# A change to a kernel

A Trainium2 kernel in Tile. Each change is traced through the code before it is run; then its result is given, and at the end why.

## The inputs

From the reference program:

~~~python
D_MODEL = 1024
BATCH = 1
SEQ = 2048
DEPTH = 1
DEC_BATCH = 8
DEC_SEQ = 8
PAST_LEN = 2048
PAGE_SIZE = 128
D_MIX = D_MODEL
A_WIDTH = D_MIX // 2
A_GROUPS = 4
A_GROUP_DIM = A_WIDTH // A_GROUPS
CHUNK = 128
B_WIDTH = D_MIX - A_WIDTH
B_HEADS = 8
B_HEAD_DIM = B_WIDTH // B_HEADS
ROT_DIM = B_HEAD_DIM // 4
ROPE_THETA = 500000.0
DILATED_CONFIGS = ((128, 1), (512, 4), (2048, 16))
WIN_MAX = 2048
MAX_DIL = 16
BAND = 128
EPS = 1e-6
IN_COLS = 3 * A_WIDTH + 4 * B_WIDTH
kernel_name = "hymba_gmlp_dilated_attn_step"
_drawn_inputs = setup_inputs
def setup_inputs(seed: int = 0) -> dict:
    key = jax.random.key(seed)
    ks = jax.random.split(key, 16)
    w_buf = min(WIN_MAX, PAST_LEN)
    nrm = jax.random.normal
    f32 = jnp.float32
    return {
        "x_prompt": nrm(ks[0], (BATCH, SEQ, D_MODEL), f32),
        "x_sample": nrm(ks[1], (DEC_BATCH, DEC_SEQ, D_MODEL), f32),
        "cache_k_win": nrm(ks[2], (DEC_BATCH, w_buf, B_HEADS, B_HEAD_DIM), f32),
        "cache_v_win": nrm(ks[3], (DEC_BATCH, w_buf, B_HEADS, B_HEAD_DIM), f32),
        "norm_g": 1.0 + 0.1 * nrm(ks[4], (D_MODEL,), f32),
        "w_in": nrm(ks[5], (D_MODEL, IN_COLS), f32) * D_MODEL ** -0.5,
        "ln_v_g": 1.0 + 0.1 * nrm(ks[6], (A_WIDTH,), f32),
        "ln_v_b": 0.1 * nrm(ks[7], (A_WIDTH,), f32),
        "w_spatial": 0.5 * nrm(ks[8], (A_GROUPS, CHUNK, CHUNK), f32) * CHUNK ** -0.5,
        "b_spatial": 1.0 + 0.1 * nrm(ks[9], (A_GROUPS, CHUNK), f32),
        "gn_a": 1.0 + 0.1 * nrm(ks[10], (A_WIDTH,), f32),
        "gn_b": 1.0 + 0.1 * nrm(ks[11], (B_WIDTH,), f32),
        "w_out": nrm(ks[12], (D_MIX, D_MODEL), f32) * D_MIX ** -0.5,
        "final_g": 1.0 + 0.1 * nrm(ks[13], (D_MODEL,), f32),
    }
def setup_inputs(seed=0):
    import zlib
    import numpy as np
    out = dict(_drawn_inputs(seed))
    spreads = {}
    factors = {}
    for name, (base, spread) in spreads.items():
        noise = np.random.default_rng([zlib.crc32(name.encode()), seed]).standard_normal(out[name].shape)
        drawn = base * np.exp(spread * noise) if base else spread * noise
        out[name] = __import__('jax').numpy.asarray(drawn.astype(out[name].dtype))
    for name, factor in factors.items():
        out[name] = (out[name] * factor).astype(out[name].dtype)
    return out
~~~

## The kernel

This version passes the check below. Parts that the changes do not touch are left out, as marked.

~~~python
import numpy as np
import concourse.bass as bass
import concourse.tile as tile
import concourse.bacc as bacc
from concourse import mybir
from concourse.bass_utils import run_bass_kernel_spmd
import concourse._compat as _compat
def _quiet(msg, *args, **kwargs):
    pass
_compat.warn_once_per_call_stack = _quiet
_compat.log.warn_once_per_call_stack = _quiet
dt = mybir.dt
F32, F32R, F16, BF16, I32 = dt.float32, dt.float32r, dt.float16, dt.bfloat16, dt.int32
AF = mybir.ActivationFunctionType
ALU = mybir.AluOpType
AX = mybir.AxisListType
PSUM = bass.MemoryType.PSUM
DRAM = bass.MemoryType.DRAM
P = 128
D = 1024
S = 2048
NT = S // P
H = 8
E = 64
W = 512
DB = 8
T = 8
PAST = 2048
EPS = 1e-6
GC = 0.044715
GS = 0.7978845608028654
NEG = -1e30
LN1024 = 6.931471805599453
VW = 2 * E + 1
XB = 4
HB = 4
CB = 1
PF = 2
XSC = 1024.0
EN = {'p': 'gpsimd', 'd': 'vector'}
E1N = 'pp'
E0N = 'pp'
DN = 'dp'
DL = 2
NS0 = 3
SLOT = 15
CHN = 1
PACE = (0, 1, 0)
GAP = 0
HQ = None
HK = ('g', 'q')
HV = ('g', 'k')
BH = ((0, ('w', 'q')), (1, ('r', 0)), (5, ('r', 1)))
PFIRST = 1
PNEXT = (1, 2)
WSC = 8192.0
MXB = 2
SPRI = 0
QS = (1, 1, 0, 0, 0)
NG = 2
GL = 5
NE = -8
WPRI = 0
KB = 2
SMB = 5
PB = 4
PTB = 10
DVELO = ()
VL = 3
TC = 600.0
PRE = 24000.0
LAG1 = 6
LAG3 = 100
SCHED = dict(schedule_with_timeline_sim=True)
# ... lines 75 to 79 left out
NK = 11
G = 2 * T * 4
def f32(ap):
    return ap.bitcast(F32)
class Filler:
    def __init__(self, gen, rate=1.0):
        self.gen = gen
        self.rate = rate
        self.owed = 0.0
        self.done = False
    def pull(self, cost):
        self.owed += cost * self.rate
        while self.owed > 0 and not self.done:
            try:
                self.owed -= next(self.gen)
            except StopIteration:
                self.done = True
    def drain(self):
        self.pull(1e12)
def kernel_body(tc, a):
    nc = tc.nc
    pe, act, dve, pool, sp = nc.tensor, nc.scalar, nc.vector, nc.gpsimd, nc.sync
    VQ, OQ, XQ, LQ, YQ = ((sp, act, pool)[i] for i in QS)
    cons = tc.alloc_tile_pool(name="cons", bufs=1)
    dram = tc.alloc_tile_pool(name="dram", bufs=1, space=DRAM)
    common = tc.alloc_tile_pool(name="common", bufs=3)
    wp = tc.alloc_tile_pool(name="wp", bufs=6)
    psP = tc.alloc_tile_pool(name="psP", bufs=2, space=PSUM)
    psT = tc.alloc_tile_pool(name="psT", bufs=2, space=PSUM)
    def const(pool_, name, shape, src, dtype=F32):
        t = pool_.tile(shape, dtype, name=name, bufs=1)
        sp.dma_start(t, src)
        return t
    ng = const(cons, "ng", [P, 8], a["ng"])
    powers = cons.tile([P, 2, 2], F32, name="powers")
    dve.memset(powers[:, 0], -0.5)
    dve.memset(powers[:, 1], 0.5)
    ones = cons.tile([P, P], F32, name="ones")
    dve.memset(ones, 1.0)
    ssa = cons.tile([P, NT + 1], F32, name="ssa")
    qsc = cons.tile([P, 3], F32, name="qsc")
    qsi = cons.tile([P, 5], F32, name="qsi")
    gc = cons.tile([P, 2], F32, name="gc")
    xd = dram.tile([NT, P, 16, P], F16, name="xd")
    xsd = dram.tile([P, 8, P], F16, name="xsd")
    qd = dram.tile([S, 4, 2 * P], F16, name="qd")
    kd = dram.tile([S, H, 3 * E], F16, name="kd")
    vd = dram.tile([4, S, 2 * VW], F16, name="vd")
    vd1 = dram.tile([S, 4, 2 * VW], F16, name="vd1")
    vsd = dram.tile([64, W], F32, name="vsd")
    hd = dram.tile([S + 64, W], F32, name="hd")
    brd = dram.tile([12, S, 2 * (E + 2)], F32, name="brd")
    def rsqrt(out, src, n):
        pool.tensor_tensor(out, src, powers[:out.shape[0], 0, 0:n], op=ALU.pow)
    def keep(i, token):
        tc.stamp_issue_order_token(i.ins, token)
        tc_last[0] = i.ins
    tc_last = [None]
    tc_prod = [None]
# ... lines 139 to 141 left out
    AFTER = mybir.DependencyInfo(mybir.DependencyClass.NoSync, mybir.DependencyReason.DATA)
    MM = 216.0
    def hold(ii, key):
        if key is not None:
            tc.add_manual_dep(ii.ins, small[key].name, AFTER, reason="behind a chain that others wait for")
    def pace(ii, what):
        if tc_prod[0] is not None and PACE[what]:
            tc.add_manual_dep(ii.ins, tc_prod[0].name, AFTER, reason="not ahead of its place among the products")
    def load_weights(src, gcol, name, ring=None, dves=(), pool_=wp, out_raws=None, held=None):
        sc = cons.tile([P, 6], F32, name=f"ws_{name}")
        gs = cons.tile([P, 2, 8], F32, name=f"wg_{name}")
        out = [None, None, sc]
        raws = out_raws if out_raws is not None else []
        def steps():
            for k in range(8):
                raw = ring(k) if ring else common.tile([P, W], F32, name="raw", tag="stg", bufs=8)
                raws.append(raw)
                pace(sp.dma_start(raw, src[k * P:(k + 1) * P]), 0)
                junk = common.tile([P, W], BF16, name="junk", tag="junk", bufs=2)
                if k in dves:
                    hold(dve.tensor_tensor_reduce(junk, raw, raw, 1.0, 0.0, op0=ALU.mult, op1=ALU.add,
                                                  accum_out=gs[:, 0, k:k + 1]), held)
                else:
                    pace(act.activation(junk, raw, AF.Square, accum_out=gs[:, 0, k:k + 1]), 1)
                yield 0.0
            dve.tensor_tensor(gs[:, 1], gcol, gcol, op=ALU.mult)
            dve.tensor_tensor(gs[:, 0], gs[:, 0], gs[:, 1], op=ALU.mult)
            dve.tensor_reduce(sc[:, 2:3], gs[:, 0], axis=AX.X, op=ALU.add)
            ps = psT.tile([P, W], F32, name="ps_w", tag="T")
            small["w", name] = pe.matmul(ps[:, 0:1], ones, sc[:, 2:3], start=True, stop=True).ins
            dve.tensor_scalar(sc[:, 3:4], ps[:, 0:1], 1e-30, None, op0=ALU.max)
            dve.tensor_scalar(sc.bitcast(I32)[:, 4:5], sc.bitcast(I32)[:, 3:4], 1, 0x7F800000,
                              op0=ALU.logical_shift_right, op1=ALU.bitwise_and)
            dve.tensor_scalar(sc[:, 1:2], sc[:, 4:5], 2.0 ** 63, None, op0=ALU.mult)
            dve.reciprocal(sc[:, 5:6], sc[:, 1:2])
            small["g", name] = dve.tensor_scalar(gs[:, 1], gcol, sc[:, 5:6], WSC, op0=ALU.mult, op1=ALU.mult).ins
            dve.tensor_scalar(sc[:, 0:1], sc[:, 1:2], 1.0 / (WSC * XSC), None, op0=ALU.mult)
            lo = out[1] = pool_.tile([P, 8, W], F16, name=f"wl_{name}", tag="w")
            hi = out[0] = pool_.tile([P, 8, W], F16, name=f"wh_{name}", tag="w")
            for k in range(8):
                ii = act.activation(hi[:, k], raws[k], AF.Copy, scale=gs[:, 1, k:k + 1])
                if k >= CHN:
                    hold(ii, ("lo", name, k - CHN))
                small["lo", name, k] = dve.scalar_tensor_tensor(lo[:, k], raws[k], gs[:, 1, k:k + 1], hi[:, k],
                                                                op0=ALU.mult, op1=ALU.subtract).ins
                yield 0.0
        return out, steps()
    def load_xT(t):
        xt = []
        for g in range(2):
            x = ph1.tile([P, 4, P], F32, name="xt", tag="x", bufs=XB)
            sp.dma_start(x, a["xT"][t][:, 4 * g:4 * g + 4])
            xt.append(x)
        return xt
    def parts(xh, t):
        if t < NT:
            return [(xh[:, k], xh[:, 8 + k]) for k in range(8)]
        return [(xh[:, k], None) for k in range(8)]
    def load_parts(t):
        xh = common.tile([P, 16, P], F16, name="xh", tag="xh", bufs=HB)
        if t < NT:
            XQ.dma_start(xh, xd[t])
        else:
            sp.dma_start(xh[:, 0:8], xsd)
        return parts(xh, t)
    def split_half(xh, x, rb, t, g, e1, e2):
        c = slice(4 * g, 4 * g + 4)
        n = P if t < NT else 64
        e1.tensor_tensor(x, x, rb[:, None, 0:n].to_broadcast([P, 4, n]), op=ALU.mult)
        hi, lo = (xh[:, c], xh[:, 8 + 4 * g:12 + 4 * g]) if t < NT else (xh[:, c, 0:64], xh[:, c, 64:128])
        act.activation(hi, x, AF.Copy)
        e2.tensor_tensor(lo, x, hi, op=ALU.subtract)
        if g == 1:
            sp.dma_start(xd[t] if t < NT else xsd, xh if t < NT else xh[:, 0:8])
    def product(hT, w, out, step=4):
        hi, lo = w[:2]
        n = 0
        for k, (hh, hl) in enumerate(hT):
            ops = [(hh, hi), (hh, lo)] + ([(hl, hi)] if hl is not None else [])
            for i, (l, r) in enumerate(ops):
                ii = pe.matmul(out, l, r[:, k], start=(k == 0 and i == 0), stop=(k == 7 and i == len(ops) - 1))
                if behind:
                    tc.add_manual_dep(ii.ins, behind.pop().name, AFTER, reason="products spread over the sample attention")
                tc_prod[0] = ii.ins
                if ticks[0] is not None:
                    ticks[0]()
                n += 1
                if n == step:
                    yield n * MM
                    n = 0
        yield n * MM
    def fold(ps, pool_, tag):
        z = pool_.tile([64, W], F32, name="z", tag=tag, bufs={"stg": 8, "g": MXB}.get(tag, 2))
        act.activation(z, ps[64:128], AF.Copy)
        dve.tensor_add(z, ps[0:64], z)
        return z
    c2 = tc.alloc_tile_pool(name="c2", bufs=1)
    mx_ = tc.alloc_tile_pool(name="mx", bufs=1)
    ph1 = tc.alloc_tile_pool(name="ph1", bufs=2)
    sam = tc.alloc_tile_pool(name="sam", bufs=2)
    samk = tc.alloc_tile_pool(name="samk", bufs=2, side="right")
    psA = tc.alloc_tile_pool(name="psA", bufs=1, space=PSUM)
    psR = tc.alloc_tile_pool(name="psR", bufs=2, space=PSUM)
    w_in = a["w_in"]
    ringed = []
    def wring(k):
        if k % 2 == 0:
            pool_, tag = ((samk, "kr"), (sam, "vr"))[k == 6]
            ringed.append(pool_.tile([P, 2, W], F32, name="raw", tag=tag, bufs=3))
        return ringed[-1][:, k % 2]
    x0 = sam.tile([P, 8, 64], F32, name="xt", tag="vr", bufs=3)
    sp.dma_start(x0, a["xsT"])
    x0 = [x0[:, 0:4], x0[:, 4:8]]
    ident = const(cons, "ident", [P, P], a["c_ident"])
    wq_raw = []
    wq, wq_s = load_weights(w_in[:, 3 * W:4 * W], ng, "q", None, (1, 3, 5, 7), out_raws=wq_raw)
    wk, wk_s = load_weights(w_in[:, 4 * W:5 * W], ng, "k", wring, (1, 3, 5, 7), held=HK)
    wv, wv_s = load_weights(w_in[:, 5 * W:6 * W], ng, "v", None, (1, 3, 5, 7), held=HV)
    WS = {0: wq, 1: wk, 2: wv}
    def power_scale(i):
        dve.tensor_scalar(qsi[:, i:i + 1], WS[i][2][:, 1:2], 1.0 / 512.0, None, op0=ALU.mult)
        dve.reciprocal(qsc[:, i:i + 1], qsi[:, i:i + 1])
    def rope(qk, cos, sin, rows):
        v = qk.rearrange("p (n e) -> p n e", e=E)[:, :, 0:16]
        n = v.shape[1]
        ta = ph1.tile([P, 16, 16], F32, name="ropa", tag="ropa", bufs=1)
        tb = ph1.tile([P, 16, 16], F32, name="ropb", tag="ropb", bufs=1)
        dve.tensor_tensor(ta[:rows, :n], v, cos[:, None, :].to_broadcast([rows, n, 16]), op=ALU.mult)
        dve.tensor_tensor(tb[:rows, :n], v, sin[:, None, :].to_broadcast([rows, n, 16]), op=ALU.mult)
        dve.tensor_add(v[:, :, 0:8], ta[:rows, :n, 0:8], tb[:rows, :n, 8:16])
        dve.tensor_add(v[:, :, 8:16], ta[:rows, :n, 8:16], tb[:rows, :n, 0:8])
    def row_scale(t, x):
        n = P if t < NT else 64
        sq = [ph1.tile([P, 4, P], F32, name="sq", tag="sq") for _ in range(2)]
        for s_, x_ in zip(sq, x):
            small["sq", t] = act.activation(s_[:, :, :n], x_, AF.Square).ins
        a_, b_ = (s_[:, :, :n] for s_ in sq)
        pool.tensor_tensor(a_, a_, b_, op=ALU.add)
        dve.tensor_add(b_[:, 0:2], a_[:, 0:2], a_[:, 2:4])
        dve.tensor_add(b_[:, 0], b_[:, 0], b_[:, 1])
        ps = psR.tile([P, W], F32, name="ps_r", tag="R")
        small["r", t] = pe.matmul(ps[:n, 0:1], b_[:, 0], ones[:, 0:1], start=True, stop=True).ins
        ss = ph1.tile([P, 2], F32, name="ss", tag="ss")
        dve.tensor_scalar(ss[:n, 0:1], ps[:n, 0:1], 1.0 / (D * XSC * XSC), EPS / (XSC * XSC), op0=ALU.mult, op1=ALU.add)
        rsqrt(ss[:n, 1:2], ss[:n, 0:1], 1)
        if t in (0, NT):
            rstd[t] = cons.tile([P, 1], F32, name=f"rstd{t}")[:n]
            dve.tensor_scalar(rstd[t], ss[:n, 1:2], 1.0 / XSC, None, op0=ALU.mult)
        dg = ph1.tile([P, P], F32, name="dg", tag="dg")
        dve.tensor_scalar(dg[:n, 0:n], ident[:n, 0:n], ss[:n, 1:2], None, op0=ALU.mult)
        ps = psR.tile([P, W], F32, name="ps_d", tag="R")
        small["d", t] = pe.matmul(ps[:, 0:n], ones[:n], dg[:n, 0:n], start=True, stop=True).ins
        rb = ph1.tile([P, P], F32, name="rb", tag="rb")
        act.activation(rb[:, 0:n], ps[:, 0:n], AF.Copy)
        return rb
    QK, VT, rstd = {}, {}, {}
    def rearr(dst, t):
        return dst.rearrange("(r a) h c -> a r (h c)", r=16)[8 * t:8 * t + 8]
    def after(t, i, ps, rs=None, held=None):
        rows = P if t < NT else 64
        if rs is None:
            rs = WS[i][2][:rows, 0:1]
        elif t == NT:
            ps = ps[:rows]
        if t == NT and i:
            ps = fold(ps, ph1, "vt")
        if i < 2:
            if i == 0:
                QK[t] = ph1.tile([P, 2 * W], F32, name="qk", tag="qk", bufs=3)
            qk = QK[t][:rows, i * W:(i + 1) * W]
            hold(act.activation(qk, ps[:rows], AF.Copy, scale=rs), held)
            if t == NT:
                rope(qk, srop[:, 0], srop[:, 1], rows)
                sample_operands(qk, i)
                if i:
                    sp.dma_start(a["k_new"], qk)
                return
            rope(qk, ropc[:, t], rops[:, t], rows)
            if i:
                sp.dma_start(a["k_win"][t * P:(t + 1) * P], qk)
            return
        vt = VT[t] = ph1.tile([P, W], F32, name="vt", tag="vt")
        act.activation(vt[:rows], ps[:rows], AF.Copy, scale=rs)
        if t == NT:
            sp.dma_start(vsd, vt[:rows])
            sp.dma_start(a["v_new"], vt[:rows])
            return
        sp.dma_start(a["v_win"][t * P:(t + 1) * P], vt)
    def halves(t, i):
        if i < 2:
            qk = QK[t][:, i * W:(i + 1) * W]
            q3 = qk.rearrange("p (h e) -> p h e", h=H)
            s = qsc[:, i:i + 1]
            if i == 0:
                st = ph1.tile([P, H, P], F16, name="q16", tag="q16")
                act.activation(st[:, :, 0:E], q3, AF.Copy, scale=s)
                dve.scalar_tensor_tensor(st[:, :, E:P], q3, s, st[:, :, 0:E], op0=ALU.mult, op1=ALU.subtract)
                sp.dma_start(qd[t * P:(t + 1) * P].rearrange("s g c -> s (g c)"), st.rearrange("p h c -> p (h c)"))
            else:
                st = ph1.tile([P, H, 3, E], F16, name="k16", tag="k16", bufs=KB)
                act.activation(st[:, :, 0:3:2], q3[:, :, None, :].to_broadcast([P, H, 2, E]), AF.Copy, scale=s)
                dve.scalar_tensor_tensor(st[:, :, 1], q3, s, st[:, :, 0], op0=ALU.mult, op1=ALU.subtract)
                sp.dma_start(rearr(kd, t), st.rearrange("p h x c -> p (h x c)"))
            return
        r0 = t * P
        vt = VT[t]
        vs = ph1.tile([P, H, VW], F16, name="vs", tag="vs")
        v3 = vt.rearrange("p (h e) -> p h e", h=H)
        act.activation(vs[:, :, 0:E], v3, AF.Copy, scale=qsc[:, 2:3])
        dve.memset(vs[:, :, E:E + 1], 1.0)
        dve.scalar_tensor_tensor(vs[:, :, E + 1:VW], v3, qsc[:, 2:3], vs[:, :, 0:E],
                                 op0=ALU.mult, op1=ALU.subtract)
        sp.dma_start(vd[:, r0:r0 + P].rearrange("g s x -> s g x"), vs.rearrange("p (g h) x -> p g (h x)", g=4))
        sp.dma_start(vd1[r0:r0 + P].rearrange("(r a) g x -> a r (g x)", a=8), vs.rearrange("p h x -> p (h x)"))
    ck, cv = a["cache_k"], a["cache_v"]
    opd = dram.tile([3, P, W], F32, name="opd")
    ops = {}
    def operand(pool_, i, load=False):
        o = ops[i] = pool_.tile([P, DB, 4, 2 * T] if i == 0 else [P, 4, P], F32, name=("qbd", "ktn")[i], bufs=1)
        flat = o.rearrange("p b j t -> p (b j t)") if i == 0 else o.rearrange("p j k -> p (j k)")
        if load:
            sp.dma_start(flat, opd[i])
        else:
            dve.memset(o, 0.0)
        return o, lambda: sp.dma_start(opd[i], flat)
    ott = cons.tile([P, 4, DB * T], F32, name="ott")
    def sample_operands(qk, i):
        ps = psT.tile([P, 4, DB * T], F32, name="ps_n", tag="T")
        for j in range(4):
            pe.transpose(ps[:, j], qk[:, j * P:(j + 1) * P], ident[:64, :64])
        o, store = operand(sam, i)
        if i:
# ... lines 374 to 380 left out
    NC = 5
    def cache_rows(c, b, g):
        if g < 4:
            return c[b].rearrange("(p r) c -> p (r c)", r=16)[:, 2 * g * W:(2 * g + 2) * W]
        first = c[b, PAST - 4 * P + 8:PAST - 4 * P + 9, 0:1]
        return bass.AP(tensor=c.tensor, offset=first.offset, ap=[[16 * W, 32], [2 * W, 4], [1, 2 * W]])
    done = []
    def pull_sample(fill, c, lag):
        with tc.high_priority(offset=SPRI):
            fill.pull(c)
        behind.clear()
        if len(done) > lag:
            behind.append(done[-1 - lag])
    class Sample:
        def __init__(self, sam, samk, pso, step):
            self.sam, self.samk, self.step = sam, samk, step
            self.mask = const(samk, "smask", [P, 10 + DB, T], a["c_smask"])
            self.ps = pso.tile([P, W], F32, name="ps_q", bufs=1)
            self.po = pso.tile([P, 4, 2 * T], F32, name="ps_o", bufs=1)
            self.raws = {"kr": {}, "vr": {}}
        def load(self, c, key, u):
            if u is None or u in self.raws[key]:
                return
            pool_ = self.samk if key == "kr" else self.sam
            r = self.raws[key][u] = pool_.tile([P, 2, W], F32, name=key, tag=key, bufs=3)
            sp.dma_start(r.rearrange("p n c -> p (n c)"), cache_rows(c, *u))
        def scores(self, b, g, kts, sm):
            o = (g // 2 % 2) * 4 + (g % 2) * 2
            for i in range(2 if g < NC - 1 else 3):
                for j in range(4):
                    c = (o + i) * G + j * 2 * T
                    k = kts[j // 2][:, j % 2, i * P:(i + 1) * P] if i < 2 else ops[1][:, j]
                    ii = pe.matmul(self.ps[:, c:c + 2 * T], k, ops[0][:, b, j], start=True, stop=True)
                    yield
            done.append(ii.ins)
            if g in (0, 2):
                return
# ... lines 418 to 423 left out
        def attend(self, b, sm):
            sam, po = self.sam, self.po
            mx = sam.tile([P, 3, G], F32, name="mx", tag="mx", bufs=3)
# ... lines 427 to 430 left out
            ps = psT.tile([P, W], F32, name="ps_x", tag="T")
            pe.transpose(ps[0:G, 0:P], mx[:, 0], ident)
            dve.tensor_reduce(mx[0:G, 2, 0:1], ps[0:G, 0:P], axis=AX.X, op=ALU.max)
            dve.tensor_scalar(mx[0:G, 1], ident[0:G, 0:G], mx[0:G, 2, 0:1], None, op0=ALU.mult)
# ... lines 435 to 437 left out
            ps = psT.tile([P, W], F32, name="ps_b", tag="T")
            pe.matmul(ps[:, 0:G], ones[0:G], mx[0:G, 1], start=True, stop=True)
            dve.tensor_tensor(sm, sm, ps[:, None, 0:G].to_broadcast([P, NK, G]), op=ALU.subtract)
            act.activation(sm, sm, AF.Exp, scale=0.125)
# ... lines 442 to 445 left out
            ps = psT.tile([P, W], F32, name="ps_n", tag="T")
            pe.matmul(ps[:, 0:G], ones, mx[:, 0], start=True, stop=True)
            dve.reciprocal(mx[:, 2], ps[:, 0:G])
            yield True
            zero = ops[1][:, 0, DB * T:]
            keep(pe.matmul(po.rearrange("p j c -> p (j c)"), self.raws["vr"][(b, 0)][:, 0, 0:P], zero,
                           start=True, stop=False), "v")
            for g in range(NC):
                vr = self.raws["vr"].pop((b, g))
                if g + 2 < NC:
                    self.load(cv, "vr", (b, g + 2))
                for i in range(2 if g < NC - 1 else 3):
                    for j in range(4):
                        v = (vr[:, i] if i < 2 else self.vn)[:, j * P:(j + 1) * P]
                        ii = pe.matmul(po[:, j], v, sm[:, 2 * g + i, j * 2 * T:(j + 1) * 2 * T],
                                       start=False, stop=(g == NC - 1 and i == 2 and j == 3))
                        keep(ii, "v")
                        yield
                done.append(ii.ins)
                if g + 1 < NC:
                    yield True
# ... lines 467 to 470 left out
        def stage(self, work):
            for end in work:
                yield self.step
                if end:
                    return
            self.active.remove(work)
        def batches(self, bs, keys_done=None):
            self.vn = self.sam.tile([P, W], F32, name="vn", bufs=1)
# ... lines 479 to 482 left out
            else:
                sp.dma_start(self.vn, opd[2])
            bs = list(bs)
            chunks = [(b, g) for b in bs for g in range(NC)]
            nxt = iter(chunks)
            late, self.active = [], []
            sms = {}
            for _ in range(2):
                self.load(ck, "kr", next(nxt, None))
            for b, g in chunks + [(None, g) for g in range(NC)]:
                if b is not None:
                    if g == 0:
                        sms[b] = self.sam.tile([P, NK, G], F32, name="sm", tag="sm", bufs=3)
                    kr = self.raws["kr"].pop((b, g))
                    self.load(ck, "kr", next(nxt, None))
                kts = []
                for x in range(2):
                    if b is not None:
                        ps = psT.tile([P, 2, 2 * P], F32, name="ps_k", tag="T")
                        for y in range(2):
                            for i in range(2):
                                j = 2 * x + y
                                pe.transpose(ps[:, y, i * P:(i + 1) * P], kr[:, i, j * P:(j + 1) * P], ident)
                                yield self.step
                        kt = self.samk.tile([P, 2, 2 * P], F32, name="kt", tag="ktt", bufs=4)
                        act.activation(kt, ps, AF.Copy)
                        kts.append(kt)
                    if x and late:
                        u = late.pop()
                        for _ in self.scores(*u):
                            yield self.step
                        if u[1] == NC - 1:
                            self.active.append(self.attend(u[0], sms.pop(u[0])))
                            if b is None and keys_done:
                                keys_done()
                    for work in list(self.active):
                        yield from self.stage(work)
                if b is not None:
                    late.append((b, g, kts, sms[b]))
            while self.active:
                yield from self.stage(self.active[0])
    def sample_out():
        ps = psT.tile([DB * T, 4, P], F32, name="ps_t", tag="T")
        for j in range(4):
            pe.transpose(ps[:, j], ott[:, j], ident)
        return ps.rearrange("p j c -> p (j c)")
    c2done = {}
    def mixer_consts():
        c2done["lng"] = const(c2, "lng", [P, W], a["ln_g"][None, :].to_broadcast([P, W]))
        c2done["lnb"] = const(c2, "lnb", [P, W], a["ln_b"][None, :].to_broadcast([P, W]))
        c2done["bsp"] = const(c2, "bsp", [P, 4], a["bs"])
        c2done["bss"] = const(c2, "bss", [64, 4], a["bss"])
        wt = c2.tile([P, 4, P], F32, name="wt")
        ws = mx_.tile([P, 4, P], F32, name="ws", tag="g", bufs=MXB)
        tril = mx_.tile([P, P], F32, name="tril", tag="va", bufs=MXB)
        sp.dma_start(tril, a["c_tril"])
        sp.dma_start(ws, a["wsT"])
        pool.tensor_tensor(wt, ws, tril[:, None, :].to_broadcast([P, 4, P]), op=ALU.mult)
        bd = c2.tile([64, 4, 64], F32, name="bd")
        b8 = mx_.tile([64, 4, T], F32, name="b8", tag="sc", bufs=2)
        sp.dma_start(b8, a["wsB"])
        bm = mx_.tile([64, DB, T], F32, name="bm", tag="u", bufs=MXB)
        sp.dma_start(bm, a["c_bdm"])
        for g in range(4):
            pool.tensor_tensor(bd[:, g].rearrange("p (b i) -> p b i", b=DB),
                               b8[:, g, None, :].to_broadcast([64, DB, T]), bm, op=ALU.mult)
        c2done["wt"], c2done["bd"] = wt, bd
    hT, xs = {}, {}
    def begin(t):
        xh = common.tile([P, 16, P], F16, name="xh", tag="xh", bufs=HB)
        hT[t] = parts(xh, t)
        return row_scale(t, xs[t]), xh
    def direct(t, behind_=()):
        n = P if t < NT else 64
        xg = []
        for g in range(2):
            x = samk.tile([P, 4, P], F32, name="xg", tag="ktt", bufs=4)
            c = slice(4 * g, 4 * g + 4)
            DENG[t < NT].tensor_tensor(x[:, :, 0:n], xs[t][g], ng[:, c, None].to_broadcast([P, 4, n]), op=ALU.mult)
            xg.append(x)
        ps = psP.tile([P, W], F32, name="ps_p", tag="P")
        for k in range(8):
            ii = pe.matmul(ps[:n], xg[k // 4][:, k % 4, 0:n], wq_raw[k], start=(k == 0), stop=(k == 7)).ins
            for k_, x in behind_:
                if k_ == k:
                    tc.add_manual_dep(ii, small[x].name, AFTER, reason="small products do not wait behind large ones")
        return ps
    E1, E0, DENG = (tuple(getattr(nc, EN[c]) for c in x) for x in (E1N, E0N, DN))
    rbh = {}
    def split(t, e1, e2):
        rb, xh = rbh[t]
        for g in range(2):
            split_half(xh, xs[t][g], rb, t, g, e1, e2)
    xs[NT] = x0
    for _ in range(8):
        next(wq_s)
    psd = {NT: direct(NT)}
    xs[0] = load_xT(0)
    xs[1] = load_xT(1)
    rbh[NT] = begin(NT)
    next(wq_s)
    rbh[0] = begin(0)
    rbh[1] = begin(1)
    psd[0] = direct(0, BH)
    for _ in wq_s:
        pass
    split(1, *E1)
    srop = const(ph1, "srop", [64, 2, 16], a["c_srop"])
    ropc = const(ph1, "ropc", [P, NT, 16], a["c_ropc"])
    rops = const(ph1, "rops", [P, NT, 16], a["c_rops"])
    for t in (NT, 0):
        after(t, 0, psd[t], rstd[t], HQ)
    for _ in range(8):
        next(wk_s)
    split(NT, dve, dve)
    for _ in wk_s:
        pass
    split(0, *E0)
    gn = const(cons, "gn", [P, 8], a["gn"])
    xs[2] = load_xT(2)
    for _ in wv_s:
        pass
    smp = Sample(sam, samk, psA, STEP1)
    fill = None
    def chunk(t, i, hooks={}, halve=True):
        ps = psP.tile([P, W], F32, name="ps_p", tag="P")
        for m, c in enumerate(product(hT[t], WS[i], ps)):
            if m in hooks:
                hooks[m]()
        after(t, i, ps)
        if t < NT and halve:
            halves(t, i)
    def prep(t):
        w_ = []
        if t >= NT:
            return [{}] * 3
        def h1():
            w_.extend(begin(t))
        def h2():
            split_half(w_[1], xs[t][0], w_[0], t, 0, *SPL)
        def h3():
            split_half(w_[1], xs[t][1], w_[0], t, 1, *SPL)
            if t + 1 < NT:
                xs[t + 1] = load_xT(t + 1)
        return [{1: h1}, {1: h2}, {3: h3}]
    SPL = (pool, dve)
    hk, hn = prep(2), prep(3)
    for i in range(3):
        power_scale(i)
        if i == 0:
            halves(0, 0)
            chunk(1, 0, hk[0])
            continue
        chunk(NT, i)
        chunk(0, i, hk[1] if i == 1 else hn[0])
        chunk(1, i, hk[2] if i == 1 else {**hn[1], **hn[2]})
    kq = []
    def keys_done():
        samk.release()
        kq.append(tc.alloc_tile_pool(name="kq", bufs=1, side="right"))
    mk = [const(c2, "mk1", [P, 2 * P], a["c_mask1"], BF16), const(c2, "mk4", [P, 2 * P], a["c_mask4"], BF16),
          const(c2, "mk16", [P, P], a["c_mask16"], BF16)]
    mixer_consts()
    fill = Filler(smp.batches(range(NB1), keys_done), RATE1)
    ticks[0] = lambda: pull_sample(fill, MM, LAG1)
    for t in range(2, NT - 2):
        hk = prep(t + 2)
        for i in range(3):
            chunk(t, i, hk[i])
    t = NT - 2
    pair_raw = []
    def ring1(k):
        if k < 6:
            return ph1.tile([P, W], F32, name="raw", tag="x" if k < 4 else "sq", bufs=XB if k < 4 else 2)
        if k == 6:
            pair_raw.append(ph1.tile([P, 2 * W], F32, name="qk", tag="qk", bufs=3))
        return pair_raw[-1][:, (k - 6) * W:(k - 5) * W]
    wva, va_s = load_weights(w_in[:, W:2 * W], ng, "va", ring1)
    wu, wu_s = load_weights(w_in[:, 0:W], ng, "u")
    wga, ga_s = load_weights(w_in[:, 2 * W:3 * W], ng, "ga", ring1)
    for _ in range(8):
        next(va_s)
    def mixed(*gens):
        for n, g in gens:
            for _ in range(n):
                yield next(g)
    for i in range(3):
        nw_s = (iter(()), mixed((8, va_s), (8, wu_s)), mixed((8, wu_s), (8, ga_s)))[i]
        def step():
            next(nw_s, None)
            next(nw_s, None)
            next(nw_s, None)
        for tt in (t, t + 1):
            chunk(tt, i, {m: step for m in range(1, 5)})
    ticks[0] = None
    fill.drain()
    behind.clear()
    done.clear()
    psR.release()
    psA.release()
    sam.release()
    ph1.release()
    at = tc.alloc_tile_pool(name="at", bufs=2)
    psS = tc.alloc_tile_pool(name="psS", bufs=2, space=PSUM)
    psO = tc.alloc_tile_pool(name="psO", bufs=2, space=PSUM)
    dve.tensor_tensor(qsi[:, 3:4], qsi[:, 0:1], qsi[:, 1:2], op=ALU.mult)
    dve.tensor_scalar(qsi[:, 3:4], qsi[:, 3:4], 0.125, None, op0=ALU.mult)
    mc = c2.tile([P, 8], F32, name="mc")
    for i, w_ in enumerate((wva, wu)):
        dve.tensor_scalar(mc[:, i:i + 1], w_[2][:, 0:1], GS * GC, None, op0=ALU.mult)
    dve.tensor_scalar(mc[:, 2:3], wva[2][:, 0:1], 0.5, None, op0=ALU.mult)
    dve.tensor_tensor(mc[:, 3:4], mc[:, 2:3], mc[:, 2:3], op=ALU.mult)
    BR = ((1, [(c, c + 1, c + 2, c + 3) for c in range(0, 16, 4)]),
          (4, [tuple((s, c) for s in range(4)) for c in range(4)]),
          (16, [(r, r + 1, r + 2, r + 3) for r in range(0, 16, 4)]))
    class Pair:
        def __init__(self, p):
            self.p = p
            pool_ = at if p % 2 else kq[0]
            self.q = pool_.tile([P, 2, S], F16, name="q", tag="q", bufs=1)
            self.k = pool_.tile([P, 2, 2, S], F16, name="k", tag="k", bufs=1)
            for h in range(2):
                for x in range(2):
                    sp.dma_start_transpose(self.k[:, h, x:x + 1], kd[:, 2 * p + h, x * E:x * E + P])
            sp.dma_start_transpose(self.q, qd[:, p])
            self.k4 = self.k.rearrange("p h x (r a) -> p h x r a", r=16)
    class Group:
        def __init__(self, pair, bi, gi, prev):
# ... lines 711 to 714 left out
            vt = self.vt = at.tile([P, 4, 2, VW], F16, name="vt2", tag="vt2", bufs=3)
# ... lines 716 to 743 left out
    class Sub:
# ... lines 745 to 759 left out
        def scores(self, x):
            g = self.g
            if x == 0:
                self.sms = []
                self.st = at.tile([P, 8], F32, name="st2", tag="st2", bufs=4)
            sm = at.tile([P, 2, 2, P], F32, name="sm2", tag="sm2", bufs=SMB)
            self.sms.append(sm)
            ps = psS.tile([P, 2, 2 * P], F32, name="ps_s2", tag="S")
            k4 = g.pair.k4
            outs = []
            for y in range(2):
# ... lines 771 to 792 left out
                outs.append((out, n))
                ii = pe.matmul(out, q, kv[0], start=True, stop=False)
                keep(ii, "s")
                if first_score:
                    tc.add_manual_dep(ii.ins, first_score.pop().name, AFTER, reason="products run while the keys load")
                keep(pe.matmul(out, q, kv[1], start=False, stop=True), "s")
            for y, (out, n) in enumerate(outs):
                u = 2 * x + y
# ... lines 801 to 806 left out
        def exps(self, x):
            for u in (2 * x, 2 * x + 1):
                sv = self.sms[x][:, u % 2, 0:self.nb[x]]
                act.activation(sv, sv, AF.Exp, bias=self.st[:, 4 + u:5 + u], scale=1.0)
        def halves(self, x):
            nb = self.nb[x]
            n = 2 * nb
            if x and self.g.d < 16:
                ps = psT.tile([P, 4, P], F32, name="ps_t2", tag="T")
                pT = at.tile([P, 8, P], F16, name="pT", tag="pT", bufs=PTB)
                for y in range(2):
                    for b in range(nb):
                        i = y * nb + b
                        pe.transpose(ps[:, i], self.sms[x][:, y, b], ident)
                        self.pts[(2 * x + y, b)] = (pT[:, i], pT[:, i + n])
                act.activation(pT[:, 0:n], ps[:, 0:n], AF.Copy)
                dve.tensor_tensor(pT[:, n:2 * n], ps[:, 0:n], pT[:, 0:n], op=ALU.subtract)
                return
            p16 = at.tile([P, 8, P], F16, name="p16", tag="p16", bufs=PB)
            pT = at.tile([P, 8, P], F16, name="pT", tag="pT", bufs=PTB)
            sv = self.sms[x][:, :, 0:nb]
            hi, lo = (p16[:, i * n:(i + 1) * n].rearrange("p (u b) k -> p u b k", b=nb) for i in range(2))
            act.activation(hi, sv, AF.Copy)
            (pool, dve)[x in DVELO].tensor_tensor(lo, sv, hi, op=ALU.subtract)
            sp.dma_start_transpose(pT[:, 0:2 * n], p16[:, 0:2 * n].rearrange("p n k -> p (n k)"))
            for y in range(2):
                for b in range(nb):
                    i = y * nb + b
                    self.pts[(2 * x + y, b)] = (pT[:, i], pT[:, i + n])
        def values(self):
            g = self.g
            po = psO.tile([P, 4, E + 1], F32, name="ps_o2", tag="O")
            for u in range(4):
                bl, j, prev = self.units[u]
                keys = [(g.vt, bl)] if prev is None else [prev, (g.vt, bl)]
                for b, (vv, vi) in enumerate(keys):
                    hi, lo = self.pts[(u, b)]
                    last = b == len(keys) - 1
                    keep(pe.matmul(po[:, u, 0:E + 1], hi, vv[:, vi, j, 0:E + 1], start=(b == 0), stop=False), "o")
                    keep(pe.matmul(po[:, u, 0:E], hi, vv[:, vi, j, E + 1:VW], start=False, stop=False), "o")
                    keep(pe.matmul(po[:, u, 0:E + 1], lo, vv[:, vi, j, 0:E + 1], start=False, stop=last), "o")
            if g.ob is None:
                g.ob = at.tile([P, 4, 2, E + 2], F32, name="ob", tag="ob", bufs=4)
# ... lines 850 to 854 left out
    def gelu2(ps, rows, i, name):
        g = mx_.tile([P, W], F32, name=name, tag=name, bufs=MXB)
        act.activation(g[:rows], ps[:rows], AF.Square, scale=w[i][2][:rows, 0:1])
        dve.scalar_tensor_tensor(g[:rows], g[:rows], 1.0 / GC, ps[:rows], op0=ALU.add, op1=ALU.mult)
        act.activation(g[:rows], g[:rows], AF.Tanh, scale=mc[:rows, i:i + 1])
        dve.scalar_tensor_tensor(g[:rows], g[:rows], 1.0, ps[:rows], op0=ALU.add, op1=ALU.mult)
        return g
    w = [wva, wu]
    wo = []
    def late(steps, n):
        with tc.high_priority(offset=WPRI):
            for _ in range(n):
                next(steps, None)
    def mixer_all():
# ... lines 869 to 875 left out
        def prod(n, i):
            ps = psP.tile([P, W], F32, name="ps_p", tag="P")
            yield from product(hs[n], w[i], ps)
            return fold(ps, mx_, "g") if order[n] == NT else ps
        def front(n):
            rows = P if order[n] < NT else 64
            sc = mx_.tile([P, 12], F32, name="sc", tag="sc", bufs=2)
# ... lines 883 to 885 left out
            st = mx_.tile([P, 6], F32, name="bst", tag="bst")
# ... lines 887 to 904 left out
        def back(n, va, u):
# ... lines 906 to 912 left out
            g = mx_.tile([P, W], F32, name="g", tag="g", bufs=MXB)
            act.activation(g[:rows], pg[:rows], AF.Tanh, scale=rh[:rows])
            dve.scalar_tensor_tensor(g[:rows], g[:rows], 1.0, pg[:rows], op0=ALU.add, op1=ALU.mult)
            pm = psP.tile([P, W], F32, name="ps_m", tag="P")
# ... lines 917 to 919 left out
            for i in range(4):
                pe.matmul(pm[:rows, i * P:(i + 1) * P], lw[:, i], va[:rows, i * P:(i + 1) * P],
                          start=True, stop=True)
            yield 4 * MM
# ... lines 924 to 939 left out
        dve.tensor_scalar(ruh, wu[2][:, 0:1], rh, 0.5, op0=ALU.mult, op1=ALU.mult)
        wo.extend(load_weights(a["w_out"][:, i * W:(i + 1) * W], gn, f"o{i}") for i in range(2))
        for n in range(2):
            yield from back(n, *first[n])
        for n in range(2, last + 1):
            yield from back(n, *(yield from front(n)))
    class Fin:
        def __init__(self, t):
            self.t = t
            self.rows = P if t < NT else 64
        def parts(self):
            self.h = load_parts(self.t)
        def load(self):
            t, rows = self.t, self.rows
            self.xn = p3.tile([P, D], F32, name="xn", tag="xn", bufs=3)
            LQ.dma_start(self.xn[:rows], a["x"][t * P:(t + 1) * P] if t < NT else a["xs"])
        def branches(self):
            t = self.t
            if t < NT:
                self.bt = p3.tile([P, 3, H, E + 2], F32, name="bt", tag="bt", bufs=2)
                LQ.dma_start(self.bt.rearrange("p i (g h) x -> p (i g) (h x)", g=4),
                             brd[:, t * P:(t + 1) * P].rearrange("i s x -> s i x"))
        def merge(self):
            t, rows = self.t, self.rows
            self.cat = p3.tile([P, D], F32, name="cat", tag="cat", bufs=2)
            LQ.dma_start(self.cat[:rows, 0:W], hd[t * P:t * P + rows])
            if t < NT:
                merge(self.bt, self.cat[:, W:D].rearrange("p (h e) -> p h e", h=H))
        def gate(self, pool_, bufs):
            t, rows = self.t, self.rows
            pg = psP.tile([P, W], F32, name="ps_p", tag="P")
            yield from product(self.h, w[3], pg)
            if t == NT:
                pg = fold(pg, common, "stg")
            g = self.g = pool_.tile([P, W], F32, name="g3", tag="g3", bufs=bufs)
            act.activation(g[:rows], pg[:rows], AF.Tanh, scale=gc[:rows, 0:1])
            dve.scalar_tensor_tensor(g[:rows], g[:rows], 1.0, pg[:rows], op0=ALU.add, op1=ALU.mult)
        def mix(self):
            t, rows, g = self.t, self.rows, self.g
            sc = self.sc = p3.tile([P, 8], F32, name="sc3", tag="sc3", bufs=4)
# ... lines 980 to 991 left out
            x = p3.tile([P, 2, D], F16, name="c16", tag="c16", bufs=CB)
# ... lines 993 to 1000 left out
        def transpose(self):
            cT = []
            for i in range(2 if self.t < NT else 1):
                cT.append(common.tile([P, 8, P], F16, name="cT", tag="stg", bufs=8))
                sp.dma_start_transpose(cT[i], self.c16[:, i])
            self.cT = [(cT[0][:, k], cT[1][:, k] if self.t < NT else None) for k in range(8)]
        def out(self, i):
            t, rows, sc = self.t, self.rows, self.sc
            c = slice(i * W, (i + 1) * W)
            ps = psY.tile([P, W], F32, name="ps_y", tag="Y")
# ... lines 1011 to 1015 left out
            junk = common.tile([P, W], BF16, name="junk", tag="junk", bufs=2)
# ... lines 1017 to 1037 left out
    def gates():
        dve.tensor_scalar(gc[:, 0:1], w[3][2][:, 0:1], 0.5, None, op0=ALU.mult)
        dve.tensor_tensor(gc[:, 1:2], gc[:, 0:1], qsi[:, 2:3], op=ALU.mult)
        fins[0].parts()
        fins[1].parts()
        for n in range(NG):
            fins[n + 2].parts()
            yield from fins[n].gate(wg[0], NG)
    def work():
        yield from mixer_all()
        yield from gates()
# ... lines 1049 to 1054 left out
    def all_subs():
        for p in range(4):
            for n, bi in enumerate((0, 1, 2) if p < 3 else (2, 1, 0)):
                prev = None
                for gi in range(4):
                    g = Group(pairs[p], bi, gi, prev)
                    if (n, gi) == PNEXT and p < 3:
                        pairs[p + 1] = Pair(p + 1)
                    for sg in range(2):
                        yield Sub(g, sg)
                    prev = g
    first_score = [tc_prod[0]]
    it = all_subs()
    NS = 96
    per = ((76 * NT + 52 + 24 * NG) * MM - PRE) / (NS - NE) / 3
    Q = []
    gb_s = None
    for i in range(-2, NS + VL):
# ... lines 1073 to 1076 left out
        if s1 is not None:
            for x in range(2):
                s1.scores(x)
            if s1.g.pair.p == 3 and not wg:
                kq[0].release()
                wg.append(tc.alloc_tile_pool(name="wg", bufs=2, side="right"))
                ww, gb_s = load_weights(w_in[:, 6 * W:7 * W], ng, "gb", None, (), wg[0])
                w.append(ww)
        if gb_s is not None:
# ... lines 1086 to 1088 left out
        for x in range(2):
            if s1 is not None:
                s1.exps(x)
            if s0 is not None:
                s0.halves(x)
            if x == 1 and sv is not None:
                sv.values()
# ... lines 1096 to 1102 left out
    p3 = tc.alloc_tile_pool(name="p3", bufs=2)
    sam3 = tc.alloc_tile_pool(name="sam3", bufs=2)
    psY = tc.alloc_tile_pool(name="psY", bufs=2, space=PSUM)
    psB = tc.alloc_tile_pool(name="psB", bufs=1, space=PSUM)
# ... lines 1107 to 1110 left out
    def merge(bt, out):
        den, m = bt[:, :, :, E], bt[:, :, :, E + 1]
        mm = p3.tile([P, H], F32, name="mm", tag="mm")
        f = p3.tile([P, 3, H], F32, name="f", tag="f")
# ... lines 1115 to 1118 left out
        dd = p3.tile([P, 3, H], F32, name="dd", tag="dd")
# ... lines 1120 to 1128 left out
    def run(gen):
        ticks[0] = lambda: pull_sample(fill, MM, LAG3)
        for _ in gen:
            pass
    N3 = len(fins)
    ahead = iter(range(NG, N3))
    def next_gate():
        n = next(ahead, None)
        if n is not None:
            if n + 2 < N3:
                fins[n + 2].parts()
            run(fins[n].gate(p3, GL + 1))
    def at_(stage, n):
        if n < N3:
            getattr(fins[n], stage)()
    def mix(n):
        if n < N3:
            if fins[n].t == NT:
                fill.drain()
            fins[n].mix()
            fins[n].transpose()
    def merged(n):
        if n < N3:
            fins[n].merge()
            at_("branches", n + 2)
# ... lines 1154 to 1180 left out
def _constants():
    f = np.float32
    inv = f(500000.0) ** (-np.arange(0, 16, 2, dtype=f) / f(16))
    def rope(pos):
        ang = pos.astype(f)[:, None] * inv[None, :].astype(f)
        c, s = np.cos(ang).astype(f), np.sin(ang).astype(f)
        return np.concatenate([c, c], 1), np.concatenate([s, -s], 1)
# ... lines 1188 to 1191 left out
    c, s = rope(np.tile(PAST + np.arange(T), DB))
    out["c_srop"] = np.ascontiguousarray(np.stack([c, s], 1))
    bf = dt.np(BF16) if hasattr(dt, "np") else None
    def band(order):
        q, k = np.arange(P)[:, None], np.concatenate([order - P, order])[None, :]
        dist = q - k
        return np.where((dist >= 0) & (dist <= P), 0.0, -3e38).astype(f)
# ... lines 1199 to 1219 left out
def _layout(v):
    c = np.ascontiguousarray
    xp, xs = v["x_prompt"].reshape(S, D), v["x_sample"].reshape(DB * T, D)
    return {
# ... lines 1224 to 1226 left out
        "cache_k": v["cache_k_win"].reshape(DB, PAST, W), "cache_v": v["cache_v_win"].reshape(DB, PAST, W),
        "ng": c(v["norm_g"].reshape(8, P).T),
        "gn": c(np.concatenate([v["gn_a"], v["gn_b"]]).reshape(8, P).T),
        "w_in": v["w_in"], "w_out": v["w_out"],
        "ln_g": v["ln_v_g"], "ln_b": v["ln_v_b"], "final_g": v["final_g"],
        "wsB": c(np.tile(v["w_spatial"][:, :T, :T].transpose(2, 0, 1), (DB, 1, 1))),
        "wsT": c(v["w_spatial"].transpose(2, 0, 1)),
        "bs": c(v["b_spatial"].T), "bss": c(np.tile(v["b_spatial"].T[:T], (DB, 1))),
    }
_INS = ("x_prompt", "x_sample", "cache_k_win", "cache_v_win", "norm_g", "w_in", "ln_v_g", "ln_v_b",
        "w_spatial", "b_spatial", "gn_a", "gn_b", "w_out", "final_g")
_OUTS = (("y_prompt", (S, D), (1, S, D)), ("y_sample", (DB * T, D), (DB, T, D)),
# ... lines 1239 to 1241 left out
def kernel(**inputs):
    nc = bacc.Bacc("TRN2", target_bir_lowering=False, num_devices=1)
    arrays = _layout({n: np.asarray(inputs[n]) for n in _INS})
    arrays.update(_constants())
    a = {n: nc.dram_tensor(n, v.shape, dt.from_np(v.dtype), kind="ExternalInput").ap()
         for n, v in arrays.items()}
    for n, shape, _ in _OUTS:
        a[n] = nc.dram_tensor(n, shape, F32, kind="ExternalOutput").ap()
    with tile.TileContext(nc, **SCHED) as tc:
        kernel_body(tc, a)
    r = run_bass_kernel_spmd(nc, [arrays], core_ids=[0])
    return tuple(np.asarray(r.results[0][n]).reshape(s) for n, _, s in _OUTS)
~~~

## The check

Each version is built for the chip and then run in the instruction-level simulator with its race detector on. The run must end, and the outputs must be finite and agree with the reference within bounds. A version can fail by a data race, a semaphore race, a deadlock, NaN or inf, wrong values, a read of memory that it has not written, or a refusal by the build. The simulator fills memory that was never written with NaN and refuses most reads of bytes that still belong to an earlier tile. Tile gives a tile its slot at its first write; tiles of one tag take their slots in the order in which the code first writes them, while other ready work may be reordered; a deadlock over slots is found when the kernel is built.

## Change 1, to the kernel above

~~~diff
--- before.py
+++ after.py
@@ -255,7 +255,8 @@
     ident = const(cons, "ident", [P, P], a["c_ident"])
     wq_raw = []
     wq, wq_s = load_weights(w_in[:, 3 * W:4 * W], ng, "q", None, (1, 3, 5, 7), out_raws=wq_raw)
-    wk, wk_s = load_weights(w_in[:, 4 * W:5 * W], ng, "k", wring, (1, 3, 5, 7), held=HK)
+    wk_raw = []
+    wk, wk_s = load_weights(w_in[:, 4 * W:5 * W], ng, "k", wring, (1, 3, 5, 7), held=HK, out_raws=wk_raw)
     wv, wv_s = load_weights(w_in[:, 5 * W:6 * W], ng, "v", None, (1, 3, 5, 7), held=HV)
     WS = {0: wq, 1: wk, 2: wv}
     def power_scale(i):
@@ -284,7 +285,7 @@
         ss = ph1.tile([P, 2], F32, name="ss", tag="ss")
         dve.tensor_scalar(ss[:n, 0:1], ps[:n, 0:1], 1.0 / (D * XSC * XSC), EPS / (XSC * XSC), op0=ALU.mult, op1=ALU.add)
         rsqrt(ss[:n, 1:2], ss[:n, 0:1], 1)
-        if t in (0, NT):
+        if t in (0, 1, NT):
             rstd[t] = cons.tile([P, 1], F32, name=f"rstd{t}")[:n]
             dve.tensor_scalar(rstd[t], ss[:n, 1:2], 1.0 / XSC, None, op0=ALU.mult)
         dg = ph1.tile([P, P], F32, name="dg", tag="dg")
@@ -552,17 +553,18 @@
         xh = common.tile([P, 16, P], F16, name="xh", tag="xh", bufs=HB)
         hT[t] = parts(xh, t)
         return row_scale(t, xs[t]), xh
-    def direct(t, behind_=()):
+    XG = {}
+    def direct(t, raws, behind_=()):
         n = P if t < NT else 64
-        xg = []
-        for g in range(2):
+        xg = XG.setdefault(t, [])
+        for g in range(0 if xg else 2):
             x = samk.tile([P, 4, P], F32, name="xg", tag="ktt", bufs=4)
             c = slice(4 * g, 4 * g + 4)
             DENG[t < NT].tensor_tensor(x[:, :, 0:n], xs[t][g], ng[:, c, None].to_broadcast([P, 4, n]), op=ALU.mult)
             xg.append(x)
         ps = psP.tile([P, W], F32, name="ps_p", tag="P")
         for k in range(8):
-            ii = pe.matmul(ps[:n], xg[k // 4][:, k % 4, 0:n], wq_raw[k], start=(k == 0), stop=(k == 7)).ins
+            ii = pe.matmul(ps[:n], xg[k // 4][:, k % 4, 0:n], raws[k], start=(k == 0), stop=(k == 7)).ins
             for k_, x in behind_:
                 if k_ == k:
                     tc.add_manual_dep(ii, small[x].name, AFTER, reason="small products do not wait behind large ones")
@@ -576,14 +578,14 @@
     xs[NT] = x0
     for _ in range(8):
         next(wq_s)
-    psd = {NT: direct(NT)}
+    psd = {NT: direct(NT, wq_raw)}
     xs[0] = load_xT(0)
     xs[1] = load_xT(1)
     rbh[NT] = begin(NT)
     next(wq_s)
     rbh[0] = begin(0)
     rbh[1] = begin(1)
-    psd[0] = direct(0, BH)
+    psd[0] = direct(0, wq_raw, BH)
     for _ in wq_s:
         pass
     split(1, *E1)
@@ -592,8 +594,10 @@
     rops = const(ph1, "rops", [P, NT, 16], a["c_rops"])
     for t in (NT, 0):
         after(t, 0, psd[t], rstd[t], HQ)
+    after(1, 0, direct(1, wq_raw), rstd[1], HQ)
     for _ in range(8):
         next(wk_s)
+    after(0, 1, direct(0, wk_raw), rstd[0])
     split(NT, dve, dve)
     for _ in wk_s:
         pass
@@ -631,10 +635,15 @@
         power_scale(i)
         if i == 0:
             halves(0, 0)
-            chunk(1, 0, hk[0])
+            halves(1, 0)
+            hk[0][1]()
             continue
         chunk(NT, i)
-        chunk(0, i, hk[1] if i == 1 else hn[0])
+        if i == 1:
+            halves(0, 1)
+            hk[1][1]()
+        else:
+            chunk(0, i, hn[0])
         chunk(1, i, hk[2] if i == 1 else {**hn[1], **hn[2]})
     kq = []
     def keys_done():
~~~

### Trace

**Step 1. The hunks in order.**
- `wk_raw` now collects the raw tiles of the k weights. They sit in tag `kr` (samk, three slots of `[P, 2, W]`) and one `vr` slot (sam).
- `row_scale` also makes `rstd[1]`, `[P, 1]` in cons.
- `direct` takes `raws` and caches its `xg` pairs in `XG` per tile (tag `ktt`, four slots of samk).
- The two old `direct` calls pass `wq_raw`.
- New calls: `after(1, 0, direct(1, wq_raw), rstd[1], HQ)` behind the NT/0 loop, and `after(0, 1, direct(0, wk_raw), rstd[0])` behind eight steps of `wk_s`. Each takes a psP slot and writes part of `QK`.
- The opening loop drops `chunk(1, 0)` and `chunk(0, 1)`. `halves` and the hooks `hk[0][1]`, `hk[1][1]` are called by hand.

**Step 2. Are all eight entries of `wk_raw` written before `direct(0, wk_raw)`?** Each trip of the first loop in `steps()` does `raws.append(raw)`, then `sp.dma_start(raw, ...)`, then ends at `yield 0.0`. Eight `next(wk_s)` leave k = 0..7 appended with their DMAs issued. `wring` places k = 0..5 in three `kr` tiles and k = 6, 7 in one `vr` tile; `x0` holds another `vr` slot, so two of three are used. Each entry `ringed[-1][:, k % 2]` is `[P, W]` F32, a legal moving operand of 512 columns. The later `act.activation(hi[:, k], raws[k], ...)` only reads them. This holds.

**Step 3. Are the `wq_raw` slots still intact at `direct(1, wq_raw)`?** They fill the eight `stg` slots. The next `stg` writer is `wv_s`, run by `for _ in wv_s`, which is written after both new calls. No `stg` tile comes in between, since `wk` uses `wring`. The bytes are intact.

**Step 4. Slots of `ktt` and psP.** `xg` first writes: NT takes slots 0 and 1, tile 0 takes 2 and 3, tile 1 takes 0 and 1 after the NT matmuls. Tile 0's pair is kept until `direct(0, wk_raw)`, and no fifth live tile is asked for before that. `kt` tiles come only with `smp.batches`, later. In psP the order is NT, 0, 1, then (0, k). The slots of NT and 0 are freed by the `act.activation(qk, ps[:rows], ...)` of the loop written just before. No wait points backwards, and no slot cycle appears.

**Step 5. `QK` and the hooks.** Tag `qk` has three slots, for NT, 0 and 1, the same three tiles as before. `after(0, 1, ...)` writes `QK[0][:, W:2W]`, and `ropc` and `rops` are already loaded. `halves(0, 1)` runs after `power_scale(1)` has written `qsc[:, 1:2]`. `hk[0][1]()` is `h1`, which calls `begin(2)`; `xs[2]` was loaded. `hk[1][1]()` is `h2` and needs `w_`, which `h1` filled. `xh` tiles NT, 0, 1, 2 fill HB = 4, and tile 3 follows `chunk(NT, 2)`, the last reader of NT's. Names and order are sound. `HQ` is None, so `hold` does nothing.

**Step 6. What does `direct(0, wk_raw)` multiply?** `XG[0]` already holds two tiles, so `range(0 if xg else 2)` is empty and the cached x·norm_g is used. It was made in `direct(0, wq_raw, BH)`, before `split(0, *E0)`. Times `rstd[0]` this is the normalised k row. The value is right.

**Step 7. What does `direct(1, wq_raw)` multiply?** `XG` has no entry 1, so `xg` is made now from `xs[1][g]`. Who wrote those bytes last? The program order is:
- `xs[1] = load_xT(1)`
- `rbh[1] = begin(1)`
- `split(1, *E1)`
- the loop `for t in (NT, 0)`
- `after(1, 0, direct(1, wq_raw), rstd[1], HQ)`

`split` calls `split_half(xh, xs[t][g], ...)`, whose first line is `e1.tensor_tensor(x, x, rb[...], op=ALU.mult)`: an in-place write of `xs[1]`. It precedes the read in program order, so Tile orders the read behind the write. No race arises, but the data is the scaled x.

**Step 8. The size of the factor.** In `row_scale`, `ss[:, 0:1]` = mean/XSC² + EPS/XSC², and its power −0.5 is XSC·rstd. `dg` and the ones matmul spread that into `rb`. Therefore `xs[1]` holds x·1024·rstd. `after` then multiplies by `rstd[1]`, in which 1024 is already divided out. `QK[1][:, 0:W]` becomes 1024·rstd times the true q. With x drawn as normal, rstd is near 1, so q for rows 128..255 is about 1024 times too large. `rope` is linear and keeps the factor.

**Step 9. What does `halves(1, 0)` do with it?** `st` is F16 and `act.activation(st[:, :, 0:E], q3, AF.Copy, scale=s)` uses s = `qsc[:, 0:1]`. The sum of squares of the gained weights is about 1024·512/1024 = 512, near 2^9. Halving its exponent field, 136 to 68, gives 2^-59, and times 2^63 gives 16. With a sum just above 512 the exponent field stays 136; with one just below it, 135, the shift gives 67 and a result of 8. `qsi` is 16/512 (or 8/512), and `qsc` is 32 (or 64).

True q has a deviation near 1, so the correct value is about 32 or 64 and stays far below 65504. With the factor it is about 32768 or 65536. With 32, any |q| above 2 overflows F16, roughly one in twenty of 128·512 values, thousands in all. With 64 it is about a third.

An overflowing `hi` becomes infinite. The next line forms q·s − `hi` with finite q·s, which is an infinity of the opposite sign.

**Step 10. Does the infinity reach an output?** `qd[128:256]` gets these halves, and `Pair` transposes them into `self.q`. The printed matmuls `pe.matmul(out, q, kv[0], ...)` and `kv[1]` contract over hi and lo together, so infinities of both signs meet in one sum and give NaN. Parts of `scores` and `merge` are left out; the printed lines already put inf into `st`.

**Step 11. Remaining places.** `rstd[1]` costs one small column. `DENG` for tile 1 is gpsimd reading and writing SBUF F32, which is legal. The new matmuls write one PSUM bank each, with `start` at k = 0, which the Trainium skill's page on PSUM requires of the first matmul of a group. Nothing here fails earlier.

**Step 12. Weighing.** The certain fault is the read of `xs[1]` after its in-place scaling. It holds on every schedule. The forecast is that the version builds and runs, and that the F16 cast of tile 1's q overflows, giving inf and then NaN in prompt rows 128..255. Were the cast to saturate instead, wrong values would follow; that is the second choice.

Verdict before the run: it produces NaN or inf (chance of passing: 3 in 100).

### Result

The version produced NaN or inf.

~~~text
NonfiniteError: q16_508 has 3108 nonfinite elements, 4.742431640625%
~~~

## Trying a fix

Steps 7 to 9 found it: `direct(1, wq_raw)` reads `xs[1]` already scaled by 1024·rstd. The 3108 nonfinite elements of `q16_508` are 4.7424 percent of 128·512, matching Step 9's |q| > 2 at scale 32. The second scale must be only 1/XSC; rows 0..127 need nothing.

~~~diff
--- before.py
+++ after.py
@@ -286,5 +286,5 @@
         dve.tensor_scalar(ss[:n, 0:1], ps[:n, 0:1], 1.0 / (D * XSC * XSC), EPS / (XSC * XSC), op0=ALU.mult, op1=ALU.add)
         rsqrt(ss[:n, 1:2], ss[:n, 0:1], 1)
-        if t in (0, 1, NT):
+        if t in (0, NT):
             rstd[t] = cons.tile([P, 1], F32, name=f"rstd{t}")[:n]
             dve.tensor_scalar(rstd[t], ss[:n, 1:2], 1.0 / XSC, None, op0=ALU.mult)
@@ -595,5 +595,5 @@
     for t in (NT, 0):
         after(t, 0, psd[t], rstd[t], HQ)
-    after(1, 0, direct(1, wq_raw), rstd[1], HQ)
+    after(1, 0, direct(1, wq_raw), 1.0 / XSC, HQ)
     for _ in range(8):
         next(wk_s)
~~~

The row now carries x·1024·rstd·g through the raw weights and is multiplied by 1/1024, a power of two, so q has its true size and its F16 half stays in range. All reads, slots and their order stay as built; only the unread `rstd[1]` goes. The remaining risk is a later fault hidden by the early stop, such as in `halves(0, 1)` or a schedule moved by the missing instruction. The order of `XG[0]`, the hooks and the raw tiles checks out. Chance of passing: 90 in 100.

The patched version passed the check.

The pass confirms that 1/XSC is the right scale for a product of the scaled `xs[1]`; the patched version was not run on a chip. The patch cures the fault and takes back only `rstd[1]`. "All reads" was too wide: the one read of `rstd[1]`, as the scale in `after`, goes with it, and that is why its write could be dropped. The product of tile 1 still waits for `rb` and the in-place multiply. "The second scale must be only 1/XSC" holds only while `direct` reads scaled bytes: building `xg` before the split would keep `rstd[1]`.

## Why change 1 failed

The deciding rule comes from the code: `direct` multiplies whatever `xs[t]` holds when it builds `xg`, so the scale given to `after` has to match those bytes. Unscaled x needs `rstd`; x·1024·rstd needs 1/XSC. Tile orders the read behind the write, but does not choose the version.

Before the change, `split(1, *E1)` ran early too, but `chunk(1, 0)` read `hT[1]` and undid XSC through `WS[i][2][:rows, 0:1]`. A chip would be harmed too: the factor is in the program, whatever its F16 cast does (not run).

The trace in hindsight. Step 7 decided it, and steps 8 and 9 hold with it. The in-place write that step 7 calls the first line of `split_half` is its first instruction; two assignments stand before it.

The first result settled two doubts: `qsc` is 32 rather than 64, which would have given about a third, and the cast gives nonfinite values in the simulator rather than saturating. Step 10's NaN further on rested partly on left-out lines of `scores` and `merge`, and the run stopped before it. The pass of the patched version agrees with steps 2 to 6: no second fault showed once the scale was right.

To carry over. When a change adds a reader of a buffer that other code rescales in place, find the last write before the new read in program order, and check that the scale applied afterwards matches what the bytes then hold; a dependency tracker orders the accesses but does not choose the version.
